# Hybrid attention and RWKV layer step with retrieved experts

A Trainium2 kernel in Tile, and a series of changes to it. Each change is traced through the code, then its result is given.

The kernel normalises the prompt, sample and meta tokens, projects them by `w_in` in 20 column blocks into the DRAM tile `mscr`, and runs RWKV and windowed attention per 128-token tile. `mix_and_retrieve` and `two_heads` then pick 16 experts per head, whose rows are either gathered by `experts` or multiplied densely over 128 blocks with gates built by `gates`. Generators in `side` and `late` are advanced a few steps at a time between the instructions of the main stream. Tiles share a fixed number of slots per tag, and a slot passes on only when every accessor of its tile has run. Tile's dependency tracking orders the engines and the DMAs, including those through DRAM tiles.

## The inputs

The reference program's inputs, by name, type and shape:

~~~text
x_prompt: float32 [1, 512, 1024]
x_sample: float32 [8, 4, 1024]
cache_k_win: float32 [1, 8, 128, 2, 64]
cache_v_win: float32 [1, 8, 128, 2, 64]
state_wkv: float32 [1, 8, 8, 64, 64]
state_shift: float32 [1, 8, 1024]
meta_tokens: float32 [16, 1024]
norm1_g: float32 [1, 1024]
w_in: float32 [1, 1024, 2560]
mu_shift: float32 [1, 1792]
w0: float32 [1, 512]
w_lora_w2: float32 [1, 64, 512]
a0: float32 [1, 512]
w_lora_a2: float32 [1, 64, 512]
w_lora_g2: float32 [1, 128, 512]
k_k: float32 [1, 512]
k_a: float32 [1, 512]
r_k: float32 [1, 8, 64]
lnx_w: float32 [1, 512]
lnx_b: float32 [1, 512]
attn_sinks: float32 [1, 8]
w_out: float32 [1, 1024, 1024]
norm2_g: float32 [1, 1024]
w_query: float32 [1, 1024, 2048]
sub_keys: float32 [1, 2, 128, 128]
expert_u: float32 [1, 16384, 1024]
expert_v: float32 [1, 16384, 1024]
final_norm_g: float32 [1024]
~~~

## The kernel

This version passes the check below. Parts that the changes do not touch are left out, as marked.

~~~python
from contextlib import ExitStack
import itertools
import numpy as np
import concourse.bass as bass
import concourse.tile as tile
from concourse import mybir
from concourse._compat import with_exitstack
F32 = mybir.dt.float32
I32 = mybir.dt.int32
U32 = mybir.dt.uint32
AF = mybir.ActivationFunctionType
OP = mybir.AluOpType
AX = mybir.AxisListType
PSUM = bass.MemoryType.PSUM
D = 1024
NM = 16
W = 128
NB = 8
NS = 4
HD = 64
NEG = -1e30
DECAY = float(np.exp(-0.5))
SP = 57
NT = 4
GAT = 5
NC = 568
NA = 256
LAG = 2
WST = 3
UV = 5
AHEAD = 280
RATE_G = 0.8
RATE_D = 3.0
LATE = 2
GA = 6
_EARLY = set("m14 pa bt kt AR RW Bn Kn Vn g dx mpa mm".split())
EARLY = 14
XB = 4
HB = 4
CONSTS = 5
ORD = [12, 13, 4, 5, 6, 7, 0, 1, 2, 3, 8, 9, 10, 11, 14, 15, 16, 17, 18, 19]
BF16 = mybir.dt.bfloat16
F32R = mybir.dt.float32r
def _constants():
    s = np.arange(128)[:, None]
# ... lines 46 to 64 left out
    ms = np.tile(ms, (4, 1))
# ... lines 66 to 73 left out
    iota16 = np.tile(np.arange(16), (128, 1))
    first = np.tile([0, 16, 32, 40, 48, 52, 56, 60] + list(range(64, 72)), (128, 1))
# ... lines 76 to 80 left out
    parts = dict(lev=lev, ak=ak, spm=spm, sel=sel, m1=m1, rope=rope, iota16=iota16, first=first,
                 rks=rks, bones=bones, ms=ms, m0=m0, ident=np.eye(128), iota=np.tile(np.arange(128), (128, 1)))
# ... lines 83 to 90 left out
_CONST, _OFF = _constants()
_MSO = _OFF["ms"][0]
def bc(ap, shape):
    return ap.to_broadcast(shape)
@with_exitstack
def hymba_step(ctx, tc, x_prompt, x_sample, cache_k, cache_v, state_wkv, state_shift, meta, norm1_g, w_in, mu, w0,
# ... lines 97 to 99 left out
    A, G, T, DM = nc.scalar, nc.gpsimd, nc.tensor, nc.sync
    marks = []
    class V:
        def __getattr__(self, name):
            def op(*args, **kw):
                r = getattr(nc.vector, name)(*args, **kw)
                marks.append(r.ins)
                return r
            return op
    V = V()
    uid = [0]
    def _t(pool, tag, bufs, shape, dt=F32):
        uid[0] += 1
        return pool.tile(list(shape), dt, tag=tag, name=f"{tag}_{uid[0]}", bufs=bufs)
    dr = ctx.enter_context(tc.tile_pool(name="dr", bufs=1, space=bass.MemoryType.DRAM))
    mscr = dr.tile([20, 128, NC], F32, name="mscr")
    hscr = dr.tile([NT, 128, D], F32, name="hscr")
    xscr = dr.tile([NT, 128, D], F32, name="xscr")
    hscr_s = dr.tile([32, D], F32, name="hscr_s")
    xscr_s = dr.tile([32, D], F32, name="xscr_s")
    sscr = dr.tile([32, 16, 128], F32, name="sscr")
    yscr = dr.tile([128, 8, 128], F32, name="yscr")
    gscr = dr.tile([16, 128, 128, 8], F32, name="gscr")
    gscr2 = dr.tile([128, 4, 128, 8], F32, name="gscr2")
    p0 = ctx.enter_context(tc.tile_pool(name="p0", bufs=1))
    fr = ctx.enter_context(ExitStack())
    cp = fr.enter_context(tc.tile_pool(name="cp", bufs=1))
    def small(n, kind, dt=F32):
        return _t(p0, "s" + kind, 4 if kind in "ABR" else 9 if kind == "C" else 7, [128, 8], dt)[:, 0:n]
    def gat(shape=(128, D)):
        return _t(p0, "gat", GAT, shape)
    def px2():
        return _t(p0, "x2", 1, [128, D])
    def ph2():
        return _t(p0, "h2", 1, [128, D])
    ident = p0.tile([128, 128], F32, name="ident")
    DM.dma_start(ident, const[:, _OFF["ident"][0]:_OFF["ident"][0] + 128])
    cst = cp.tile([128, _MSO], F32, name="cst")
    def C(name):
        o, shp = _OFF[name]
        n = int(np.prod(shp))
        a = cst[:, o:o + n]
        if len(shp) == 2:
            a = a.rearrange("p (a b) -> p a b", b=shp[1])
        elif len(shp) == 3:
            a = a.rearrange("p (a b c) -> p a b c", b=shp[1], c=shp[2])
        return a
    def transpose(out, in_):
        k = in_.shape[0]
        if in_.shape[1] == 128 and len(in_.shape) == 2:
            T.transpose(out, in_, ident[:k, :k])
        else:
            T.matmul(out, in_, ident[:k, :k], start=True, stop=True)
    few = p0.tile([128, 4], F32, name="few")
    epsn, epsg, half3, one = (few[:, i:i + 1] for i in range(4))
    for t, x in ((epsn, 1e-5), (epsg, 64e-5), (half3, 1.5), (one, 1.0)):
        V.memset(t, x)
    def rms(x, out, rows, g, kind="D", junk=None):
        ss, v, y, a = (small(1, kind)[:rows] for _ in range(4))
        A.activation(out if junk is None else junk, x, AF.Square, accum_out=ss)
        A.activation(y, ss, AF.Sqrt, scale=1.0 / D, bias=epsn[:rows])
        A.activation(v, ss, AF.Identity, scale=1.0 / D, bias=epsn[:rows])
        V.reciprocal(y, y)
        A.activation(a, y, AF.Square)
        A.mul(a, a, v)
        A.activation(a, a, AF.Identity, scale=-0.5, bias=half3[:rows])
        A.mul(y, y, a)
        V.scalar_tensor_tensor(out, x, y, g[:rows], OP.mult, OP.mult)
    hB = [[_t(p0, *(("gat", GAT) if 2 * g + x < GAT else ("x2", 1)), [128, 3, NC + 2 - NA], F32R) for x in range(2)]
          for g in range(3)]
    def project(blk, wt, ws, p, h, n, own, o, c0):
        DM.dma_start(wt, w_in[0][:, blk * 128:(blk + 1) * 128].rearrange("(k p) c -> p k c", p=128))
        wH, wL = ws
        A.copy(wH, wt)
        V.tensor_tensor(wL, wt, wH.bitcast(F32), OP.subtract)
        for k in range(8):
            H, L = h(k)
            for w, x in ((wH, H), (wH, L), (wL, H)):
                T.matmul(p[:, 0:n], w[:, k, :], x, start=(k == 0 and x is H and w is wH), stop=(k == 7 and w is wL))
        if blk < 14:
            A.mul(own[:, 0:n - 1], p[:, 1:n], om_c[:, blk:blk + 1])
            V.scalar_tensor_tensor(o[:, 0:n - 1], p[:, 0:n - 1], mu_c[:, blk:blk + 1], own[:, 0:n - 1], OP.mult, OP.add)
        else:
            A.copy(o[:, 0:n - 1], p[:, 1:n])
        DM.dma_start(mscr[blk][:, c0:c0 + n - 1], o[:, 0:n - 1])
    bones = C("bones")
    iota16, first = p0.tile([128, 16], F32, name="iota16"), p0.tile([128, 16], F32, name="first")
    for t, c in ((iota16, "iota16"), (first, "first")):
        DM.dma_start(t, const[:, _OFF[c][0]:_OFF[c][0] + 16])
    er = fr.enter_context(tc.tile_pool(name="er", bufs=1, side="right"))
    pe = fr.enter_context(tc.tile_pool(name="pe", bufs=1, space=PSUM, side="right"))
    def st(tag, bufs, shape, dt=F32):
        return _t(er if tag in _EARLY else sb, tag, bufs, shape, dt)
    def ax(shape):
        return st("ax", 3, shape)
    def dx(shape):
        return st("dx", 3, shape)
    side, due = [], [0.0]
    def beside(n):
        due[0] += n
        while side and due[0] >= 1.0:
            due[0] -= 1.0
            if next(side[0], None) is None:
                side.pop(0)
        due[0] = min(due[0], 1.0)
    def pA():
        return _t(pe, "pA", 1, [128, 512])
    def pB():
        return _t(pp, "pB", 2, [128, 512])
    def pC():
        return _t(pp, "pC", 2, [128, 512])
    def pD():
        return _t(pp, "pD", 2, [128, 512])
    def pQ():
        return _t(pe, "pQ", 1, [128, 512])
# ... lines 215 to 221 left out
    Sst = cp.tile([128, 4, 64], F32, name="Sst")
    Sbd = cp.tile([128, 4, 2, 64], F32, name="Sbd")
    V.memset(Sbd, 0.0)
    def rwkv_prep(c0, n, more=None):
# ... lines 226 to 232 left out
        def pat():
            return st("mpa", 6, [128, 4, 17]) if meta_ else st("pa", 6, [128, 4, 129])
        def pa(n_=n):
            return pat()[:, :, 0:n_]
# ... lines 237 to 268 left out
        def bch(c):
            return bc(c.unsqueeze(2), [128, 4, n])
# ... lines 271 to 281 left out
        if meta_:
            bt, kt = (room[2][:, o:o + 64].rearrange("p (a b) -> p a b", b=n) for o in (512, 576))
            AR = room[2][:, 640:768].rearrange("p (a c b) -> p a c b", a=4, c=2)
        else:
            bt = st("bt", 1, [128, 4, 128])[:, :, 0:n]
            kt = st("kt", 1, [128, 4, 128])[:, :, 0:n]
            if special:
                own = ax([128, D])
                AR = own[:, 672:992].rearrange("p (a c b) -> p a c b", a=4, c=2)
            else:
                AR = st("AR", 1, [128, 4, 2, 128])
# ... lines 293 to 309 left out
        if special:
            RW = st("h2T", 1, [128, 2, 8, 64])
            Bn, Kn, Vn, gn = (st(x, 2 if x == "sco0" else 1, [128, 512]) for x in ("sco0", "sco0", "ce", "sco1"))
        elif meta_:
            RW = room[0].rearrange("p (c h d) -> p c h d", c=2, h=8)
            Bn, Kn, Vn = room[1][:, 0:512], room[1][:, 512:1024], room[2][:, 0:512]
        else:
            RW = st("RW", 1, [128, 2, 8, 64])
# ... lines 318 to 338 left out
    def wkv_local(r):
# ... lines 340 to 342 left out
        pL = pC if meta_ else pB
        def lt(tag, bufs, *shape):
            return st("m" + tag, bufs, [128, *shape, 16]) if meta_ else st(tag, bufs, [128, *shape, 128])[..., 0:n]
        lev = C("lev")
# ... lines 347 to 352 left out
        LT, RB, X = [], [], []
        for hg in range(2):
            LTa = lt("LT", 2, 4)
            if special:
                RBT = ys[:, 512 + 160 * hg:672 + 160 * hg].rearrange("p (a b) -> p a b", b=n)
            elif not meta_:
                RBT = st("RB", 2, [128, 4, 128])
            for hb in range(2):
                pb = 64 * hb
                AK = lt("AK", 1, 2, 2)
# ... lines 363 to 385 left out
        def part(x, k, c):
            if n % 2 ** (k + 1):
                return x.unsqueeze(2)
            return x.rearrange("p q (b c w) -> p q b c w", c=2, w=2 ** k)[:, :, :, c, :]
# ... lines 390 to 396 left out
        def some(k):
            m = n if n % 2 ** (k + 1) else n // 2
            w = n if m == n else 2 ** k
            return pL()[:n, 0:4 * m].rearrange("p (q b w) -> p q b w", q=4, w=w)
        def q4():
            return pL()[:, 0:4 * n].rearrange("p (a b) -> p a b", a=4)
        for hg in range(2):
            XT = lt("XT", 2, 4)
# ... lines 405 to 407 left out
        for k in range(1, 4 if meta_ else 6):
            xs = []
            for hg in range(2):
# ... lines 411 to 413 left out
                XP = lt("XP", 2, 4)
# ... lines 415 to 426 left out
        if n == 128:
            xs = []
            for hg in range(2):
# ... lines 430 to 432 left out
                XP = st("XP", 2, [128, 4, 128])
# ... lines 434 to 489 left out
        M = st("M", 1, [128, 4, 128])
# ... lines 491 to 531 left out
    def wkv_chain(r, l, ycat):
        ends = r["ends"]
        S0 = st("S0", 1, [128, 4, 64])
        V.tensor_tensor(S0, Sst, bc(ends[:, :, 1:2], [128, 4, 64]), OP.mult)
        for hb in range(2):
            pb = 64 * hb
            A.copy(Sbd[pb:pb + 64, :, hb, :], S0[pb:pb + 64])
        pC_ = pC()[:, 0:256].rearrange("p (a b) -> p a b", a=4)
        for blk in range(4):
            T.matmul(pC_[:, blk, :], l["M"][:, blk, :], S0[:, blk, :], start=True, stop=True)
        V.tensor_tensor(Sst, pC_, l["Sl"], OP.add)
        V.tensor_tensor(Sst, Sst, bc(ends[:, :, 0:1], [128, 4, 64]), OP.mult)
        pY = pC()
        for blk in range(4):
            T.matmul(pY[:, 128 * blk:128 * blk + 128], l["R2T"][:, blk, :], Sbd[:, blk].rearrange("p a b -> p (a b)"),
                     start=True, stop=True)
        Y = st("gn", 2, [128, 512])
        V.tensor_tensor(Y, pY, l["Yl"].rearrange("p a b -> p (a b)"), OP.add)
        gn_out(r, Y, ycat)
# ... lines 551 to 574 left out
    def sample_state(r, l, s0T):
# ... lines 576 to 590 left out
        U = l["U"]
# ... lines 592 to 633 left out
    kTA = cp.tile([128, 2, 16 + 512], F32, name="kTA")
    vms = cp.tile([16, 128], F32, name="vms")
    def qkv_nat(qk, rows, ti):
        z = st("qkvn", 2, [128, 832])[:rows]
        p = pC()
        p2 = pC()
        for j in range(4):
            transpose(p[:rows, 128 * j:128 * j + 128], qk[:, j, :])
        for j in range(2):
            transpose(p2[:rows, 128 * j:128 * j + 128], qk[:, 4 + j, :])
        A.copy(z[:, 0:512], p[:rows, :])
        A.copy(z[:, 512:640], p2[:rows, 0:128])
        A.copy(z[:, 704:832], p2[:rows, 128:256])
        x = z[:, 0:640].rearrange("p (h d) -> p h d", d=64)[:, :, 0:16].rearrange("p h (a b) -> p h a b", a=2)
        rp = C("rope")
        co = bc(rp[:rows, ti, 0, :].unsqueeze(1), [rows, 10, 8])
        si = bc(rp[:rows, ti, 1, :].unsqueeze(1), [rows, 10, 8])
        uw = st("rope", 1, [128, 2, 10, 2, 8])[:rows]
        u, w = uw[:, 0], uw[:, 1]
        for a in range(2):
            G.tensor_tensor(u[:, :, a, :], x[:, :, a, :], co, OP.mult)
            G.tensor_tensor(w[:, :, a, :], x[:, :, a, :], si, OP.mult)
        G.tensor_tensor(x[:, :, 0, :], u[:, :, 0, :], w[:, :, 1, :], OP.subtract)
        G.tensor_tensor(x[:, :, 1, :], u[:, :, 1, :], w[:, :, 0, :], OP.add)
        A.copy(z[:, 640:704], z[:, 512:576])
        return z
# ... lines 660 to 675 left out
    def attend_prompt(i, z, zprev, ycat):
# ... lines 677 to 691 left out
        for g in range(2):
            S = ax([128, 4, 256])[:, :, 0:nk]
# ... lines 694 to 705 left out
            for hp in range(2):
                PT = st("PT", 2, [128, 2, 2, 128])
# ... lines 708 to 731 left out
    def attend_sample(zs, yT):
# ... lines 733 to 762 left out
        for g in range(2):
            pb = 64 * g
            S = ax([128, 1, 1056])
# ... lines 766 to 774 left out
            for half in range(2):
# ... lines 776 to 779 left out
                PT = st("PT", 2, [128, 512])
# ... lines 781 to 787 left out
            PT = st("PT", 2, [32, 128])
            A.copy(PT, p[0:32, 0:128])
            T.matmul(pO[:, 0:64], PT, zs[0:32, 704 + 64 * g:768 + 64 * g], start=False, stop=True)
            O = st("so", 2, [128, 64])
# ... lines 792 to 797 left out
    def weights(w, nb):
        wt = st("wst", WST, [128, 8, 128])
        DM.dma_start(wt, w[0][:, nb * 128:(nb + 1) * 128].rearrange("(k p) c -> p k c", p=128))
        return wt
    def top16(src, vals, idx):
        V.max(vals[:, 0:8], src)
        V.max_index(idx[:, 0:8], vals[:, 0:8], src)
        V.match_replace(src, vals[:, 0:8], src, -3.0e38)
        V.max(vals[:, 8:16], src)
        V.max_index(idx[:, 8:16], vals[:, 8:16], src)
    held = []
    def mix_and_retrieve(items):
# ... lines 810 to 838 left out
            def put(half, p):
                A.copy(h2T[:, 4 * half:4 * half + 4, c0:c0 + rows], p[:, :, 0:rows])
# ... lines 841 to 843 left out
        for g in range(4):
            scs = [st(f"sco{x}", 2 - x, [128, 4, 128])[:it[1]] for x, it in enumerate(items[::-1])][::-1]
            for j in range(4):
# ... lines 847 to 851 left out
                for k in range(8):
                    T.matmul(p[:, 0:tot], wt[:, k, :], h2T[:, k, :], start=(k == 0), stop=(k == 7))
                qT = st("qq", 2, [128, 160])[:, 0:tot]
                A.copy(qT, p[:, 0:tot])
                for x, (it, o) in enumerate(zip(items, offs)):
                    T.matmul(ps[:it[1], x, j % 2, :], qT[:, o:o + it[1]], skT[:, hc % 2, :], start=True, stop=True)
                if j % 2:
                    for x, (it, sc) in enumerate(zip(items, scs)):
                        A.copy(sc[:, j - 1:j + 1, :], ps[:it[1], x])
            for it, sc in zip(items, scs):
                if isinstance(it[5], bass.AP):
                    DM.dma_start(it[5][:, 4 * g:4 * g + 4, :], sc)
                else:
                    two_heads(sc, [x[:, 32 * g:32 * g + 32] for x in it[5]], front_tile)
    def front_tile(kind, shape, dt=F32):
        return st(*dict(vals=("vals", 2), idx=("idxu", 2), top=("top", 2), sel=("sel", 2), sm=("hl", 4), cand=("cand", 2),
                        eq=("ce", 1), res=("res", 2), d1=("d1", 2))[kind], shape, dt)
    def two_heads(sc, dst, tile_):
        vals, idx = tile_("vals", [128, 2, 2, 16]), tile_("idx", [128, 2, 2, 16], U32)
        for j in range(4):
            top16(sc[:, j, :], vals[:, j // 2, j % 2, :], idx[:, j // 2, j % 2, :])
        idf = idx.bitcast(F32)
        V.tensor_copy(idf, idx)
        cand = tile_("cand", [128, 2, 72])
        for c0, a0_, na, nb in ((0, 0, 2, 16), (32, 2, 2, 8), (48, 4, 4, 4), (64, 8, 8, 1)):
            G.tensor_tensor(cand[:, :, c0:c0 + na * nb].rearrange("p h (a b) -> p h a b", b=nb),
                            bc(vals[:, :, 0, a0_:a0_ + na].unsqueeze(3), [128, 2, na, nb]),
                            bc(vals[:, :, 1, 0:nb].unsqueeze(2), [128, 2, na, nb]), OP.add)
        def sm(dt=F32):
            return tile_("sm", [128, 2, 16], dt)
        top, sel, d1 = tile_("top", [128, 2, 16]), tile_("sel", [128, 2, 16], U32), tile_("d1", [128, 2, 16])
        for h in range(2):
            top16(cand[:, h, :], top[:, h, :], sel[:, h, :])
        pf = sm()
        V.tensor_copy(pf, sel)
        m = sm()
        V.tensor_scalar(m, pf, 32.0, 8.0, OP.is_ge, OP.mult)
        for lim, x in ((48.0, 4.0), (64.0, 3.0)):
            t = sm()
            V.tensor_scalar(t, pf, lim, x, OP.is_ge, OP.mult)
            V.tensor_tensor(m, m, t, OP.add)
        mu_ = sm(U32)
        V.tensor_scalar(mu_, m, -1.0, 15.0, OP.mult, OP.add)
        V.tensor_tensor(sel, sel, mu_, OP.bitwise_and)
        bf = mu_.bitcast(F32)
        V.tensor_copy(bf, sel)
        G.tensor_copy(d1[:, :, 0:1], idf[:, :, 0, 0:1])
        G.tensor_tensor(d1[:, :, 1:16], idf[:, :, 0, 1:16], idf[:, :, 0, 0:15], OP.subtract)
        full = [128, 2, 16, 16]
        res = dst[0:2] if len(dst) == 3 else [tile_("res", [128, 32]) for _ in range(2)]
        for r, tab, pos, op, val in ((res[0], first, pf, OP.is_le, d1), (res[1], iota16, bf, OP.is_equal, idf[:, :, 1, :])):
            eq = tile_("eq", full)
            V.tensor_tensor(eq, bc(tab.unsqueeze(1).unsqueeze(1), full), bc(pos.unsqueeze(3), full), op)
            G.tensor_tensor(eq, eq, bc(val.unsqueeze(2), full), OP.mult)
            V.tensor_reduce(r.rearrange("p (h k) -> p h k", h=2), eq, AX.X, OP.add)
        if len(dst) == 2:
            V.scalar_tensor_tensor(dst[0], res[0], 128.0, res[1], OP.mult, OP.add)
        gate = dst[-1].rearrange("p (a b) -> p a b", a=2)
        V.tensor_tensor(gate, top, bc(top[:, :, 0:1], [128, 2, 16]), OP.subtract)
        A.activation(gate, gate, AF.Exp)
        su, rd = small(2, "R"), small(2, "R")
        V.tensor_reduce(su, gate, AX.X, OP.add)
        V.reciprocal(rd, su)
        V.tensor_tensor(gate, gate, bc(rd.unsqueeze(2), [128, 2, 16]), OP.mult)
    def experts(h2, ei, gate, nk, acc, fresh):
        pre = _t(p0, "pre", 1, [128, 128])
        def rows(w, use):
            held = []
            for k in range(nk):
                r = gat()
                G.indirect_dma_start(out=r, out_offset=None, in_=w[0],
                                     in_offset=bass.IndirectOffsetOnAxis(ap=ei[:, k:k + 1], axis=0))
                held.append((k, r))
                if len(held) > LAG:
                    use(*held.pop(0))
                yield True
            for x in held:
                use(*x)
        def dot(k, u):
            V.tensor_tensor_reduce(out=u, in0=u, in1=h2, scale=1.0, scalar=0.0, op0=OP.mult, op1=OP.add,
                                   accum_out=pre[:, k:k + 1])
# ... lines 933 to 937 left out
        def add(k, v):
            if k == 0 and fresh:
                V.tensor_scalar(acc, v, act[:, 0:1], None, OP.mult)
            else:
                V.scalar_tensor_tensor(acc, v, act[:, k:k + 1], acc, OP.mult, OP.add)
        yield from rows(ev, add)
    def finish(x2, y, rows, dst, gf, kind="F"):
        rms(x2[:rows], y[:rows], rows, gf, kind)
        DM.dma_start(dst, y[:rows])
    def final_g(t):
        G.dma_start(t, fin_g.partition_broadcast(128))
        return t
    def sample_experts():
# ... lines 951 to 954 left out
        def mk():
            box.append(px2())
            return box[0]
# ... lines 958 to 966 left out
        finish(xs2, gat(), 32, y_s.rearrange("b s d -> (b s) d"), final_g(gat()))
    def tile_experts(i, ei, ga, h2, x2=None):
        def mk():
            if x2 is None:
                box.append(px2())
                G.dma_start(box[0], xscr[i])
            return box[0]
        box = [] if x2 is None else [x2]
        yield from experts(h2, ei, ga, 128, mk, False)
        finish(box[0], gat(), 128, y_p[0, 128 * i:128 * i + 128, :], final_g(gat()))
    def load_qk(c0, n):
        qk = st("qk6", 1, [128, 6, 128])[:, :, 0:n]
        DM.dma_start(qk, mscr[14:20, :, c0:c0 + n].rearrange("k p c -> p k c"))
        return qk
    def sample_qk():
        t = load_qk(0, 40)
        qk = st("PT", 2, [128, 6, 32])
        for j in range(6):
            A.copy(qk[:, j, :].rearrange("p (b s) -> p b s", s=4),
                   t[:, j, :].rearrange("p (b f) -> p b f", f=5)[:, :, 0:4])
        return qk
    def place(c):
        return _t(p0, "ei" + c, 1, [128, 128], I32), _t(p0, "ga" + c, 1, [128, 128])
# ... lines 990 to 992 left out
    def ycat(i):
        if i not in ycats:
            ycats[i] = ax([128, D])
        return ycats[i]
    locals_ = {}
    def local(i):
        r = preps.pop(i, None) or rwkv_prep(SP - 1 + 128 * i, 128)
        locals_[i] = r, wkv_local(r)
    def recur(i):
        local(i)
        wkv_chain(*locals_[i], ycat(i))
    def attend(i):
        z = zs[i] = qkv_nat(load_qk(SP - 1 + 128 * i, 128), 128, i)
        if i == 3:
            DM.dma_start(kw_p[0, 0].rearrange("w g d -> w (g d)"), z[:, 512:640])
            DM.dma_start(vw_p[0, 0].rearrange("w g d -> w (g d)"), z[:, 704:832])
        attend_prompt(i, z, zs.get(i - 1), ycat(i))
    def rest(i, places):
        yT = dx([128, 8, 128])
        def put(half, p):
            A.copy(yT[:, 4 * half:4 * half + 4, :], p)
        h_transposed(ycats[i], 128, put, pC)
        it = [(yT, 128, x_prompt[0, 128 * i:128 * i + 128, :], xscr[i] if i else px2(), hscr[i] if i else None, places)]
        if i == 1:
            it.insert(0, (yTs, 32, x_sample.rearrange("b s d -> (b s) d"), xscr_s, hscr_s, sscr))
        mix_and_retrieve(it)
    preps = {}
    rksel = cp.tile([128, 4, 8], F32, name="rksel")
    lora = cp.tile([128, 512], F32, name="lora")
    g2s = cp.tile([128, 512], F32, name="g2s")
    lnw = cp.tile([128, 512], F32, name="lnw")
    lnb = cp.tile([128, 512], F32, name="lnb")
    snk = cp.tile([128, 8], F32, name="snk")
    snks = cp.tile([128, 2], F32, name="snks")
    skT = p0.tile([128, 2, 128], F32, name="skT")
    d0s = cp.tile([128, SP], F32, name="d0s")
    with ExitStack() as px:
        pj = px.enter_context(tc.tile_pool(name="pj", bufs=1))
        pq = px.enter_context(tc.tile_pool(name="pq", bufs=1, space=PSUM))
        def jps(tag="ps", bufs=6):
            return _t(pq, tag, bufs, [128, 512])
        def jx():
            return _t(pj, "x", XB, [128, D])
        g1 = pj.tile([128, D], F32, name="g1")
        DM.dma_start(g1, norm1_g[0].partition_broadcast(128))
        xS = jx()
        DM.dma_start(xS[0:32, :], x_sample.rearrange("b s d -> (b s) d"))
        DM.dma_start(xS[32:48, :], meta)
        hS = _t(pj, "h", HB, [128, D])
        V.memset(hS[32:64, :], 0.0)
        DM.dma_start(hS[64:72, :], state_shift[0])
        vec = pj.tile([30, 128], F32, name="vec")
        DM.dma_start(vec[0:14, :], mu[0].rearrange("(a p) -> a p", p=128))
        for i, a in enumerate((w0, a0, k_k, k_a)):
            DM.dma_start(vec[14 + 4 * i:18 + 4 * i, :], a[0].rearrange("(a p) -> a p", p=128))
        pv = jps()
        transpose(pv[:, 0:30], vec)
        vecs = cp.tile([128, 30], F32, name="vecs")
        A.copy(vecs, pv[:, 0:30])
        om_c = cp.tile([128, 14], F32, name="om_c")
        V.tensor_scalar(om_c, vecs[:, 0:14], -1.0, 1.0, OP.mult, OP.add)
        mu_c, w0_c, a0_c, kk_c, ka_c = vecs[:, 0:14], vecs[:, 14:18], vecs[:, 18:22], vecs[:, 22:26], vecs[:, 26:30]
        hA = [pj.tile([128, 8, NA], F32R, name=f"hA{x}") for x in "HL"]
        zero = pj.tile([128, 8, 1], F32, name="zero")
# ... lines 1057 to 1059 left out
        def transposed(h, half, rows):
            p = jps().rearrange("p (a b) -> p a b", a=4)
            for j in range(4):
                k = 4 * half + j
                transpose(p[:, j, 0:rows], h[:rows, k * 128:(k + 1) * 128])
            return p
        def put(src, dst):
            A.copy(dst[0], src)
            V.tensor_tensor(dst[1], src, dst[0].bitcast(F32), OP.subtract)
        def put_tile(i):
            x = jx()
            DM.dma_start(x, x_prompt[0, 128 * i:128 * (i + 1), :])
            h = _t(pj, "h", HB, [128, D])
            rms(x, h, 128, g1)
            if i == 3:
                DM.dma_start(sh_p[0:1, 0, :], h[127:128, :])
            c0 = SP + 128 * i
            for half in range(2):
                p = transposed(h, half, 128)
                n = min(128, NA - c0)
                if n > 0:
                    put(p[:, :, 0:n], [t[:, 4 * half:4 * half + 4, c0:c0 + n] for t in hA])
                o = max(0, NA - 1 - c0)
                for g in range(3):
                    k0, k1 = max(3 * g, 4 * half), min(3 * g + 3, 4 * half + 4)
                    if o < 128 and k0 < k1:
                        c = c0 + o - NA + 1
                        put(p[:, k0 - 4 * half:k1 - 4 * half, o:128],
                            [t[:, k0 - 3 * g:k1 - 3 * g, c:c + 128 - o] for t in hB[g]])
        rms(xS[0:48, :], hS[0:48, :], 48, g1)
        DM.dma_start(sh_s[0], hS[3:32:4, :])
        grp = lambda t: t[:, 0:40].rearrange("p (b f) -> p b f", f=5)
        for half in range(2):
            p = transposed(hS, half, 72)
# ... lines 1094 to 1096 left out
                put(p[:, j, 64:72], [grp(x)[:, :, 0] for x in t])
                put(p[:, j, 32:48], [x[:, 41:57] for x in t])
        put_tile(0)
        put_tile(1)
        def parameters():
            DM.dma_start(cst, const[:, 0:_MSO])
            rkr = pj.tile([4, 128], F32, name="rkr")
            DM.dma_start(rkr, r_k[0].rearrange("(a h) d -> a (h d)", h=2))
            pv = jps()
            transpose(pv[:, 0:4], rkr)
            V.tensor_tensor(rksel, C("rks"), bc(pv[:, 0:4].unsqueeze(2), [128, 4, 8]), OP.mult)
            DM.dma_start(lora[0:64, :], w2[0])
            DM.dma_start(lora[64:128, :], a2[0])
            DM.dma_start(g2s, g2[0])
            DM.dma_start(lnw, lnx_w[0].partition_broadcast(128))
            DM.dma_start(lnb, lnx_b[0].partition_broadcast(128))
            DM.dma_start(snk, sinks[0].partition_broadcast(128))
            for hl in range(4):
                DM.dma_start(snks[32 * hl:32 * hl + 32, :],
                             sinks[0].rearrange("(g h) -> h g", g=2)[hl].partition_broadcast(32))
            for c in range(2):
                skr = _t(pj, "skr", 2, [128, 128])
                DM.dma_start(skr, sub_keys[0, c])
                pv = jps()
                transpose(pv[:, 0:128], skr)
                A.copy(skT[:, c, :], pv[:, 0:128])
            V.memset(d0s, 1.0)
            V.memset(d0s[:, 0:45:5], 0.0)
        for n, blk in enumerate(ORD):
            if n in (2, 4):
                put_tile(1 + n // 2)
            if n == CONSTS:
                parameters()
            if n == EARLY:
                preps[0] = rwkv_prep(SP - 1, 128, jps)
            wt = _t(pj, "wst", 4, [128, 8, 128])
            ws = [_t(pj, f"w{x}", 2, [128, 8, 128], F32R) for x in "HL"]
            project(blk, wt, ws, jps(), lambda k: [t[:, k, :] for t in hA], NA, _t(pj, "own", 2, [128, NA]),
                    _t(pj, "po", 3, [128, NA]), 0)
    sb = fr.enter_context(tc.tile_pool(name="sb", bufs=1))
    pp = fr.enter_context(tc.tile_pool(name="pp", bufs=1, space=PSUM))
    def meta_wkv():
        r = rwkv_prep(40, 16)
        wkv_local(r)
        meta_state(r)
    def meta_keys():
        zM = qkv_nat(load_qk(40, 16), 16, 5)
# ... lines 1144 to 1147 left out
        A.copy(kTA[:, :, 0:16], pk[:, 0:128].rearrange("p (a b) -> p a b", a=2)[:, :, 0:16])
    ycats[0] = ax([128, D])
    def sample_wkv():
        s0T = sample_s0()
        r = rwkv_prep(0, 40)
        l = wkv_local(r)
        ycS = sample_state(r, l, s0T)
        p = pC().rearrange("p (a b) -> p a b", a=4)
        for j in range(4):
            transpose(p[:, j, 0:40], ycS[0:40, 128 * j:128 * j + 128])
        for j in range(4):
            A.copy(yTs[:, j, :].rearrange("p (b s) -> p b s", s=4),
                   p[:, j, 0:40].rearrange("p (b f) -> p b f", f=5)[:, :, 0:4])
    def project_rest():
        n = NC + 2 - NA
        for blk in range(20):
            wt = st("h2T", 1, [128, 8, 128])
            ws = [st("wst", WST, [128, 8, 128], F32R),
                  st("wst", WST, [128, 8, 128], F32R) if blk % 2 else _t(p0, "h2", 1, [128, 8, 128], F32R)]
            project(blk, wt, ws, pD(), lambda k: [t[:, k % 3, :] for t in hB[k // 3]], n, st("ce", 1, [128, n]),
                    st("sco0", 2, [128, n]), NA - 1)
    yTs = st("yTs", 1, [128, 8, 32])
    gather_mark = []
    def first_gathers():
        side.append(tile_experts(0, *pl0, *held))
        gather_mark.append(len(marks))
    def sample_heads():
        sc = st("sco0", 2, [128, 4, 128])
        for kg in range(4):
            DM.dma_start(sc[32 * kg:32 * kg + 32], sscr[:, 4 * kg:4 * kg + 4, :])
        two_heads(sc, [x[:, 0:32] for x in plS], front_tile)
        side.append(sample_experts())
    meta_keys()
    attend(0)
    meta_wkv()
    local(0)
    wkv_chain(*locals_[0], ycat(0))
    project_rest()
    rest(0, pl0)
    sample_wkv()
    first_gathers()
    zS = qkv_nat(sample_qk(), 32, 4)
    recur(1)
    attend_sample(zS, yTs)
    attend(1)
    rest(1, dsel[0])
    sample_heads()
    recur(2)
    attend(2)
    rest(2, dsel[1])
    recur(3)
    attend(3)
    yT3 = dx([128, 8, 128])
    def put(half, p):
        A.copy(yT3[:, 4 * half:4 * half + 4, :], p)
# ... lines 1203 to 1211 left out
    def sel_transposed(i, ps, x):
        p = ps()
        for c in range(3):
            T.transpose(p[:, 128 * c:128 * c + 128], dsel[i][c], ident)
        A.copy(x, p[:, 0:384].rearrange("p (a b) -> p a b", a=3))
        return [x[:, c] for c in range(3)]
    def one_hot_table():
        iot = dt_("aL", 2, [128, 128])
        DM.dma_start(iot, const[:, _OFF["iota"][0]:_OFF["iota"][0] + 128])
        its = dt_("vL", 2, [128, 128, 8], BF16)
        A.copy(its, bc(iot.unsqueeze(2), [128, 128, 8]))
        return its, iot
    def gates(its, sel, ps, put):
        i1T, i2T, gaT = sel
        its, iot = its
        ib = dt_("aH", 2, [128, 2, 128], BF16)
        for c, x in enumerate((i1T, i2T)):
            A.copy(ib[:, c], x)
        for n, t8 in enumerate(range(0, 128, 8)):
            ob = dt_("uL", 2, [128, 128, GA], BF16)
            o0, o1 = dt_("uH", 2, [128, 8, 128]), dt_("vH", 2, [128, 8, 128])
            V.tensor_tensor(o0.rearrange("p t j -> p j t"), its, bc(ib[:, 0, t8:t8 + 8].unsqueeze(1), [128, 128, 8]), OP.is_equal)
            V.tensor_tensor(ob, its[:, :, 0:GA], bc(ib[:, 1, t8:t8 + GA].unsqueeze(1), [128, 128, GA]), OP.is_equal)
            for q0 in (0, 4):
                p = ps()
                for q in range(q0, q0 + 4):
                    t = slice(t8 + q, t8 + q + 1)
                    if q < GA:
                        A.mul(o1[:, q, :], ob[:, :, q], gaT[:, t])
                    else:
                        V.tensor_scalar(o1[:, q, :], iot, i2T[:, t], gaT[:, t], OP.is_equal, OP.mult)
                    T.matmul(p[:, 128 * (q - q0):128 * (q - q0) + 128], o0[:, q, :], o1[:, q, :], start=True, stop=True)
                put(t8 + q0, p)
            with tc.issue_after(marks[-1]):
                beside(RATE_G)
    ND = 256
    dn = ctx.enter_context(tc.tile_pool(name="dn", bufs=1))
    dp = ctx.enter_context(tc.tile_pool(name="dp", bufs=1, space=PSUM))
    def dt_(tag, bufs, shape, dt=F32):
        return _t(dn, tag, bufs, shape, dt)
    def dps():
        return _t(dp, "w", 4, [128, 512])
    hH = dn.tile([128, 8, ND], F32R, name="dhH")
    hL = dn.tile([128, 8, ND], F32R, name="dhL")
    for i in range(2):
        hn = dt_("uv", UV, [128, 2, D])[:, 0]
        DM.dma_start(hn, hscr[1 + i])
        for half in range(2):
# ... lines 1260 to 1266 left out
    acc = [dp.tile([128, 2, ND], F32, name=f"acc{c}", bufs=1) for c in range(4)]
    euv = eu[0].rearrange("(i j) d -> i j d", j=128)
    evv = ev[0].rearrange("(i j) d -> i j d", j=128)
    def block_in(j):
        uv = dt_("uv", UV, [128, 2, D])
        un, vn = uv[:, 0], uv[:, 1]
        DM.dma_start(un, euv[:, j, :])
        DM.dma_start(vn, evv[:, j, :])
        uH = dt_("uH", 2, [128, 8, 128], F32R)
        uL = dt_("uL", 2, [128, 8, 128], F32R)
        for half in range(2):
            p = dps().rearrange("p (a b) -> p a b", a=4)
            for q in range(4):
                k = 4 * half + q
                T.transpose(p[:, q, :], un[:, 128 * k:128 * k + 128], ident)
            ks = slice(4 * half, 4 * half + 4)
            A.copy(uH[:, ks, :], p)
            sub = V.tensor_tensor(uL[:, ks, :], p, uH[:, ks, :].bitcast(F32), OP.subtract).ins
        vH = dt_("vH", 2, [128, D], F32R)
        vL = dt_("vL", 2, [128, D], F32R)
        A.copy(vH, vn)
        G.tensor_tensor(vL, vn, vH.bitcast(F32), OP.subtract)
        return (uH, uL, vH, vL), sub
# ... lines 1290 to 1304 left out
    def block_v(j, x):
        vH, vL, aH, aL = x
        for d in range(8):
            o = acc[d // 2][:, d % 2, :]
            ds_ = slice(128 * d, 128 * d + 128)
            T.matmul(o, vH[:, ds_], aH, start=(j == 0 and d % 2 == 0), stop=False, skip_group_check=True)
            T.matmul(o, vH[:, ds_], aL, start=False, stop=False, skip_group_check=True)
            T.matmul(o, vL[:, ds_], aH, start=False, stop=(j == 127), skip_group_check=True)
    gA, gB = dt_("gA", 1, [128, 32, 128]), dn.tile([128, 64, 128], F32, name="gB")
    sg = [None]
    def stage(t, p):
        if t % 16 == 0:
            sg[0] = dt_("uv", UV, [128, 16, 16, 8])
        A.copy(sg[0][:, :, t % 16:t % 16 + 4, :], p.rearrange("p (t g j) -> p g t j", t=4, j=8))
        if t % 16 == 12:
            DM.dma_start(gscr[:, :, t - 12:t + 4, :].rearrange("g p t j -> p g (t j)"),
                         sg[0].rearrange("p g t j -> p g (t j)"))
    def keep(t, p):
        if t % 64 == 0:
            sg[0] = dt_("uv", UV, [128, 4, 64, 8])
        pv = p.rearrange("p (t j) -> p j t", t=4)
        A.copy(gA[:, :, t:t + 4], pv[:, 0:32])
        A.copy(gB[:, :, t:t + 4], pv[:, 32:96])
        A.copy(sg[0][:, :, t % 64:t % 64 + 4, :], p.rearrange("p (t g j) -> p g t j", t=4, j=8)[:, 12:16])
        if t % 64 == 60:
            DM.dma_start(gscr2[:, :, t - 60:t + 4, :], sg[0])
    def late_tile(kind, shape, dt=F32):
        return dt_("l" + kind, 6 if kind == "sm" else 1 if kind == "eq" else 2, shape, dt)
    def late():
        x2 = dt_("lx", 1, [128, D])
        DM.dma_start(x2, x_prompt[0, 384:512, :])
        yT = dt_("ly", 1, [128, 8, 128])
        DM.dma_start(yT, yscr)
        def weights_of(w, n):
            wt = dt_("uv", UV, [128, 8, 256])
            DM.dma_start(wt, w[0][:, 256 * n:256 * n + 256].rearrange("(k p) c -> p k c", p=128))
            return wt
        for n in range(4):
            wt = weights_of(w_out, n)
            p = dps()[:, 0:256]
            for k in range(8):
                T.matmul(p, yT[:, k, :], wt[:, k, :], start=(k == 0), stop=(k == 7))
            o = x2[:, 256 * n:256 * n + 256]
            V.tensor_tensor(o, o, p, OP.add)
            yield True
        gj = dt_("uv", UV, [128, 2, D])
        DM.dma_start(gj[:, 0], norm2_g[0].partition_broadcast(128))
        DM.dma_start(xscr[3], x2)
        rms(x2, x2, 128, gj[:, 0], "E", gj[:, 1])
        yield True
        h2T = dt_("ly", 1, [128, 8, 128])
        def put(half, p):
            A.copy(h2T[:, 4 * half:4 * half + 4, :], p)
        h_transposed(x2, 128, put, dps)
        yield True
        for g in range(4):
            sc = dt_("lsc", 1, [128, 4, 128])
            for j0 in (0, 2):
                wt = weights_of(w_query, 2 * g + j0 // 2)
                for j in range(2):
                    p = dps()
                    for k in range(8):
                        T.matmul(p[:, 0:128], wt[:, k, 128 * j:128 * j + 128], h2T[:, k, :], start=(k == 0), stop=(k == 7))
                    qT = dt_("lq", 1, [128, 128])
                    A.copy(qT, p[:, 0:128])
                    T.matmul(p[:, 128:256], qT, skT[:, j, :], start=True, stop=True)
                    A.copy(sc[:, j0 + j, :], p[:, 128:256])
                yield True
            two_heads(sc, [x[:, 32 * g:32 * g + 32] for x in pl1], late_tile)
        side.append(tile_experts(3, *pl1, x2))
    for n in range(AHEAD):
        with tc.issue_after(marks[gather_mark[0]]):
            beside(1)
    more = late()
    its = one_hot_table()
    sels = [sel_transposed(0, dps, dt_("selT", 1, [128, 3, 128])), sel_transposed(1, dps, dt_("lsc", 1, [128, 3, 128]))]
    gates(its, sels[0], dps, stage)
    gates(its, sels[1], dps, keep)
    gl = {}
    def gate_of(j):
        if j % 8 == 0:
            gl[0] = dt_("gl", 2, [128, 128, 8])
            DM.dma_start(gl[0], gscr[j // 8])
        if j == 44:
            gl[1] = dt_("gA", 1, [128, 4, 128, 8])
            DM.dma_start(gl[1], gscr2)
        own = gA[:, j, :] if j < 32 else gB[:, j - 32, :] if j < 96 else gl[1][:, (j - 96) // 8, :, j % 8]
        return gl[0][:, :, j % 8], own
    ins = {j: block_in(j)[0] for j in range(2)}
    mid, last = block_u(ins.pop(0), gate_of(0))
    for j in range(128):
        nxt, mark = None, last
        if j < 127:
            nxt, last = block_u(ins.pop(j + 1), gate_of(j + 1))
        if j < 126:
            ins[j + 2], sub = block_in(j + 2)
        block_v(j, mid)
        mid = nxt
        for _ in range(LATE):
            next(more, None)
        with tc.issue_after(mark), tc.issue_after(sub):
            beside(RATE_D)
    oT = gB[:, 0:16, :].rearrange("p a b -> p (a b)").rearrange("p (a b) -> p a b", b=ND)
    for c in range(4):
        A.copy(oT[:, 2 * c:2 * c + 2, :], acc[c])
    gfd = final_g(dt_("uv", UV, [128, 2, D])[:, 0])
    for i in range(2):
        xy = dt_("uv", UV, [128, 2, D])
        x2, y = xy[:, 0], xy[:, 1]
        DM.dma_start(x2, xscr[1 + i])
# ... lines 1415 to 1421 left out
        finish(x2, y, 128, y_p[0, 128 * (i + 1):128 * (i + 1) + 128, :], gfd, "E")
    beside(1000)
_INS = ['x_prompt', 'x_sample', 'cache_k_win', 'cache_v_win', 'state_wkv', 'state_shift', 'meta_tokens', 'norm1_g',
        'w_in', 'mu_shift', 'w0', 'w_lora_w2', 'a0', 'w_lora_a2', 'w_lora_g2', 'k_k', 'k_a', 'r_k', 'lnx_w', 'lnx_b',
        'attn_sinks', 'w_out', 'norm2_g', 'w_query', 'sub_keys', 'expert_u', 'expert_v', 'final_norm_g']
_OUTS = [(1, 512, 1024), (8, 4, 1024), (1, 1, 128, 2, 64), (1, 1, 128, 2, 64), (1, 1, 8, 64, 64), (1, 1, 1024),
         (1, 8, 128, 2, 64), (1, 8, 128, 2, 64), (1, 8, 8, 64, 64), (1, 8, 1024)]
def kernel(**inputs):
# ... lines 1430 to 1433 left out
    for name in _INS:
        a = np.ascontiguousarray(inputs[name])
        arrays[f"in_{name}_dram"] = a
        args.append(nc.dram_tensor(f"in_{name}_dram", a.shape, mybir.dt.from_np(a.dtype), kind="ExternalInput").ap())
    arrays["in_const_dram"] = _CONST
    args.append(nc.dram_tensor("in_const_dram", _CONST.shape, F32, kind="ExternalInput").ap())
    for i, shape in enumerate(_OUTS):
        args.append(nc.dram_tensor(f"out_{i}_dram", shape, F32, kind="ExternalOutput").ap())
# ... lines 1442 to 1446 left out
~~~

## The check

Each version is built for the chip and then run in the instruction-level simulator with its race detector on. The run must end, and the outputs must be finite and agree with the reference within bounds. A version can fail by a data race (a PSUM bank conflict among them), a semaphore race, a deadlock, NaN or inf, wrong values, a read of memory that it has not written, or a refusal by the build. The simulator fills memory that was never written with NaN and refuses most reads of bytes that still belong to an earlier tile. Tile gives a tile its slot at its first write; tiles of one tag take their slots in the order in which the code first writes them, while other ready work may be reordered; a deadlock over slots is found when the kernel is built.

## Change 1, to the kernel above

~~~diff
--- before.py
+++ after.py
@@ -182,18 +182,17 @@
         else:
             A.copy(o[:, 0:n - 1], p[:, 1:n])
         DM.dma_start(mscr[blk][:, c0:c0 + n - 1], o[:, 0:n - 1])
+    hB_dram = dr.tile([6, 128, 3, NC + 2 - NA], F32, name="hBs")
     bones = C("bones")
     iota16, first = p0.tile([128, 16], F32, name="iota16"), p0.tile([128, 16], F32, name="first")
-    for t, c in ((iota16, "iota16"), (first, "first")):
-        DM.dma_start(t, const[:, _OFF[c][0]:_OFF[c][0] + 16])
     er = fr.enter_context(tc.tile_pool(name="er", bufs=1, side="right"))
     pe = fr.enter_context(tc.tile_pool(name="pe", bufs=1, space=PSUM, side="right"))
     def st(tag, bufs, shape, dt=F32):
         return _t(er if tag in _EARLY else sb, tag, bufs, shape, dt)
-    def ax(shape):
-        return st("ax", 3, shape)
-    def dx(shape):
-        return st("dx", 3, shape)
+    def ax(shape, dt=F32):
+        return st("ax", 3, shape, dt)
+    def dx(shape, dt=F32):
+        return st("dx", 3, shape, dt)
     side, due = [], [0.0]
     def beside(n):
         due[0] += n
@@ -1033,11 +1032,14 @@
             return _t(pq, tag, bufs, [128, 512])
         def jx():
             return _t(pj, "x", XB, [128, D])
-        g1 = pj.tile([128, D], F32, name="g1")
-        DM.dma_start(g1, norm1_g[0].partition_broadcast(128))
         xS = jx()
         DM.dma_start(xS[0:32, :], x_sample.rearrange("b s d -> (b s) d"))
         DM.dma_start(xS[32:48, :], meta)
+        xin = [jx() for _ in range(2)]
+        for i, x in enumerate(xin):
+            DM.dma_start(x, x_prompt[0, 128 * i:128 * (i + 1), :])
+        g1 = pj.tile([128, D], F32, name="g1")
+        DM.dma_start(g1, norm1_g[0].partition_broadcast(128))
         hS = _t(pj, "h", HB, [128, D])
         V.memset(hS[32:64, :], 0.0)
         DM.dma_start(hS[64:72, :], state_shift[0])
@@ -1067,8 +1069,9 @@
             A.copy(dst[0], src)
             V.tensor_tensor(dst[1], src, dst[0].bitcast(F32), OP.subtract)
         def put_tile(i):
-            x = jx()
-            DM.dma_start(x, x_prompt[0, 128 * i:128 * (i + 1), :])
+            x = xin[i] if i < 2 else jx()
+            if i >= 2:
+                DM.dma_start(x, x_prompt[0, 128 * i:128 * (i + 1), :])
             h = _t(pj, "h", HB, [128, D])
             rms(x, h, 128, g1)
             if i == 3:
@@ -1100,6 +1103,8 @@
         put_tile(1)
         def parameters():
             DM.dma_start(cst, const[:, 0:_MSO])
+            for t, c in ((iota16, "iota16"), (first, "first")):
+                DM.dma_start(t, const[:, _OFF[c][0]:_OFF[c][0] + 16])
             rkr = pj.tile([4, 128], F32, name="rkr")
             DM.dma_start(rkr, r_k[0].rearrange("(a h) d -> a (h d)", h=2))
             pv = jps()
@@ -1125,6 +1130,10 @@
         for n, blk in enumerate(ORD):
             if n in (2, 4):
                 put_tile(1 + n // 2)
+            if n == 5:
+                for g in range(3):
+                    for x in range(2):
+                        DM.dma_start(hB_dram[2 * g + x], hB[g][x].bitcast(F32))
             if n == CONSTS:
                 parameters()
             if n == EARLY:
@@ -1160,11 +1169,15 @@
                    p[:, j, 0:40].rearrange("p (b f) -> p b f", f=5)[:, :, 0:4])
     def project_rest():
         n = NC + 2 - NA
+        hR = [[(ax, dx)[x]([128, 3, n], F32R) for x in range(2)] for g in range(3)]
+        for g in range(3):
+            for x in range(2):
+                DM.dma_start(hR[g][x].bitcast(F32), hB_dram[2 * g + x])
         for blk in range(20):
-            wt = st("h2T", 1, [128, 8, 128])
+            wt = st("AR", 1, [128, 8, 128])
             ws = [st("wst", WST, [128, 8, 128], F32R),
-                  st("wst", WST, [128, 8, 128], F32R) if blk % 2 else _t(p0, "h2", 1, [128, 8, 128], F32R)]
-            project(blk, wt, ws, pD(), lambda k: [t[:, k % 3, :] for t in hB[k // 3]], n, st("ce", 1, [128, n]),
+                  st("wst", WST, [128, 8, 128], F32R) if blk % 2 else st("RW", 1, [128, 8, 128], F32R)]
+            project(blk, wt, ws, pD(), lambda k: [t[:, k % 3, :] for t in hR[k // 3]], n, st("ce", 1, [128, n]),
                     st("sco0", 2, [128, n]), NA - 1)
     yTs = st("yTs", 1, [128, 8, 32])
     gather_mark = []
@@ -1182,8 +1195,8 @@
     meta_wkv()
     local(0)
     wkv_chain(*locals_[0], ycat(0))
+    rest(0, pl0)
     project_rest()
-    rest(0, pl0)
     sample_wkv()
     first_gathers()
     zS = qkv_nat(sample_qk(), 32, 4)
~~~

The change saves `hB` to a DRAM buffer `hB_dram`, reloads it into `ax` and `dx` tiles in `project_rest`, which now follows `rest(0, pl0)`, and moves several input loads. Two things are to be checked: whether every element of `hB[g][x]` that the copy into `hB_dram` reads has been written, and whether the six `hR` tiles can all hold `ax` and `dx` slots throughout `project_rest`.

`put_tile` picks the planes of `hB` by `k0, k1 = max(3 * g, 4 * half), min(3 * g + 3, 4 * half + 4)`. For `g` = 0 and 1 the two halves together cover planes 0 to 2. For `g` = 2, half 0 gives 6 and 4, which is empty, and half 1 gives 6 and 8, so planes 0 and 1 are written. Plane 2 would be block 8 of an input whose 1024 columns make blocks 0 to 7.

`DM.dma_start(hB_dram[2 * g + x], hB[g][x].bitcast(F32))` reads all three planes. With `g` = 2 and `x` = 0 it reads the fifth `gat` tile, plane 2 of which is unwritten, and the simulator refuses the read. No matmul would use that plane, since `k` ends at 7, which is plane 1 of `hR[2]`.

The `hR` list opens three `ax` and three `dx` tiles for three slots each. `rest(0, pl0)` reads `ycats[0]` and its `yT` beforehand, and `project` uses neither tag, so this place holds.

Verdict: it reads memory that it has not written, or goes out of bounds.

Result: the version read memory that it had not written, or went out of bounds.

~~~text
RuntimeError: Attempt to read data for sbuf tensor gat_5_84 (id: 13) accessed memory that's partially uninitialized
~~~

## Change 2, to the kernel above

This one passes the check and is taken as given; a later change starts from it.

~~~diff
--- before.py
+++ after.py
@@ -1038,6 +1038,11 @@
         xS = jx()
         DM.dma_start(xS[0:32, :], x_sample.rearrange("b s d -> (b s) d"))
         DM.dma_start(xS[32:48, :], meta)
+        xin = [jx() for _ in range(2)]
+        for i, x in enumerate(xin):
+            DM.dma_start(x, x_prompt[0, 128 * i:128 * (i + 1), :])
+        g1 = pj.tile([128, D], F32, name="g1")
+        DM.dma_start(g1, norm1_g[0].partition_broadcast(128))
         hS = _t(pj, "h", HB, [128, D])
         V.memset(hS[32:64, :], 0.0)
         DM.dma_start(hS[64:72, :], state_shift[0])
@@ -1100,6 +1105,8 @@
         put_tile(1)
         def parameters():
             DM.dma_start(cst, const[:, 0:_MSO])
+            for t, c in ((iota16, "iota16"), (first, "first")):
+                DM.dma_start(t, const[:, _OFF[c][0]:_OFF[c][0] + 16])
             rkr = pj.tile([4, 128], F32, name="rkr")
             DM.dma_start(rkr, r_k[0].rearrange("(a h) d -> a (h d)", h=2))
             pv = jps()
~~~

## Change 3, to the kernel above

~~~diff
--- before.py
+++ after.py
@@ -1245,8 +1245,8 @@
             with tc.issue_after(marks[-1]):
                 beside(RATE_G)
     ND = 256
-    dn = ctx.enter_context(tc.tile_pool(name="dn", bufs=1))
-    dp = ctx.enter_context(tc.tile_pool(name="dp", bufs=1, space=PSUM))
+    dn = ctx.enter_context(tc.tile_pool(name="dn", bufs=1, reuse_waits="tile"))
+    dp = ctx.enter_context(tc.tile_pool(name="dp", bufs=1, space=PSUM, reuse_waits="tile"))
     def dt_(tag, bufs, shape, dt=F32):
         return _t(dn, tag, bufs, shape, dt)
     def dps():
@@ -1329,7 +1329,7 @@
         if t % 64 == 60:
             DM.dma_start(gscr2[:, :, t - 60:t + 4, :], sg[0])
     def late_tile(kind, shape, dt=F32):
-        return dt_("l" + kind, 6 if kind == "sm" else 1 if kind == "eq" else 2, shape, dt)
+        return dt_("l" + kind, 4 if kind == "sm" else 2 if kind in ("vals", "cand") else 1, shape, dt)
     def late():
         x2 = dt_("lx", 1, [128, D])
         DM.dma_start(x2, x_prompt[0, 384:512, :])
~~~

The change gives the pools `dn` and `dp` `reuse_waits="tile"` and sets the slot counts in `late_tile` to four for `sm`, two for `vals` and `cand`, and one for the rest. Two things are to be checked: whether four `lsm` slots cover the `sm` tiles live together in `two_heads`, and whether one `lres` slot covers the `res` tiles live together when `dst` is `pl1`.

`two_heads` calls `sm()` five times: `pf`, `m`, one `t` in each of two trips, and `mu_`. The first `t` is last read by `V.tensor_tensor(m, m, t, OP.add)` in its own trip, so its slot is free for `mu_`. Then `pf`, `m`, the second `t` and `mu_` make four, and four `lsm` slots suffice.

`late` passes `[x[:, 32 * g:32 * g + 32] for x in pl1]`, and `tile_experts(3, *pl1, x2)` takes `pl1` as `ei` and `ga`, so `len(dst)` is 2 and `res` consists of two `tile_("res", [128, 32])` tiles. In `late_tile`, `res` now falls to the last case, one slot.

The first trip's `V.tensor_reduce` writes `res[0]` and takes it. The second trip's reduce must write `res[1]` and waits for it. `res[0]` is released only after `V.scalar_tensor_tensor(dst[0], res[0], 128.0, res[1], OP.mult, OP.add)`, which also reads `res[1]` and so follows the waiting write. One slot, two tiles live together: the circle closes in the first group, and the build finds a deadlock.

Verdict: it deadlocks.

Result: the version deadlocked.

~~~text
DeadlockException: Deadlock detected!
Tile gA_2930_15245 (needed by I-15246, InstDMACopy from kernel.py::1390) is waiting for a slot of tag 'gA' of pool 'dn' (bufs=1); all of that tag's slots are held by gA_1716_8037.
Tile lres_2332_11225 (needed by I-11233, InstTensorReduce from kernel.py::105) is waiting for a slot of tag 'lres' of pool 'dn' (bufs=1); all of that tag's slots are held by lres_2331_11224.
Tile leq_2374_11452 (needed by I-11453, InstTensorTensor from kernel.py::105) is waiting for a slot of tag 'leq' of pool 'dn' (bufs=1); all of that tag's slots are held by leq_2334_11230.
Tile lidx_2411_11641 (needed by I-11643, InstMaxIndex from kernel.py::105) is waiting for a slot of tag 'lidx' of pool 'dn' (bufs=1); all of that tag's slots are held by lidx_2362_11394.
[cut]
~~~

## Change 4, on top of change 2

~~~diff
--- before.py
+++ after.py
@@ -182,18 +182,17 @@
         else:
             A.copy(o[:, 0:n - 1], p[:, 1:n])
         DM.dma_start(mscr[blk][:, c0:c0 + n - 1], o[:, 0:n - 1])
+    hB_dram = dr.tile([6, 128, 3, NC + 2 - NA], F32, name="hBs")
     bones = C("bones")
     iota16, first = p0.tile([128, 16], F32, name="iota16"), p0.tile([128, 16], F32, name="first")
-    for t, c in ((iota16, "iota16"), (first, "first")):
-        DM.dma_start(t, const[:, _OFF[c][0]:_OFF[c][0] + 16])
     er = fr.enter_context(tc.tile_pool(name="er", bufs=1, side="right"))
     pe = fr.enter_context(tc.tile_pool(name="pe", bufs=1, space=PSUM, side="right"))
     def st(tag, bufs, shape, dt=F32):
         return _t(er if tag in _EARLY else sb, tag, bufs, shape, dt)
-    def ax(shape):
-        return st("ax", 3, shape)
-    def dx(shape):
-        return st("dx", 3, shape)
+    def ax(shape, dt=F32):
+        return st("ax", 3, shape, dt)
+    def dx(shape, dt=F32):
+        return st("dx", 3, shape, dt)
     side, due = [], [0.0]
     def beside(n):
         due[0] += n
@@ -1033,8 +1032,6 @@
             return _t(pq, tag, bufs, [128, 512])
         def jx():
             return _t(pj, "x", XB, [128, D])
-        g1 = pj.tile([128, D], F32, name="g1")
-        DM.dma_start(g1, norm1_g[0].partition_broadcast(128))
         xS = jx()
         DM.dma_start(xS[0:32, :], x_sample.rearrange("b s d -> (b s) d"))
         DM.dma_start(xS[32:48, :], meta)
@@ -1132,6 +1129,10 @@
         for n, blk in enumerate(ORD):
             if n in (2, 4):
                 put_tile(1 + n // 2)
+            if n == 5:
+                for g in range(3):
+                    for x in range(2):
+                        DM.dma_start(hB_dram[2 * g + x][:, 0:min(3, 8 - 3 * g)], hB[g][x][:, 0:min(3, 8 - 3 * g)].bitcast(F32))
             if n == CONSTS:
                 parameters()
             if n == EARLY:
@@ -1167,11 +1168,15 @@
                    p[:, j, 0:40].rearrange("p (b f) -> p b f", f=5)[:, :, 0:4])
     def project_rest():
         n = NC + 2 - NA
+        hR = [[(ax, dx)[x]([128, 3, n], F32R) for x in range(2)] for g in range(3)]
+        for g in range(3):
+            for x in range(2):
+                DM.dma_start(hR[g][x][:, 0:min(3, 8 - 3 * g)].bitcast(F32), hB_dram[2 * g + x][:, 0:min(3, 8 - 3 * g)])
         for blk in range(20):
-            wt = st("h2T", 1, [128, 8, 128])
+            wt = st("AR", 1, [128, 8, 128])
             ws = [st("wst", WST, [128, 8, 128], F32R),
-                  st("wst", WST, [128, 8, 128], F32R) if blk % 2 else _t(p0, "h2", 1, [128, 8, 128], F32R)]
-            project(blk, wt, ws, pD(), lambda k: [t[:, k % 3, :] for t in hB[k // 3]], n, st("ce", 1, [128, n]),
+                  st("wst", WST, [128, 8, 128], F32R) if blk % 2 else st("RW", 1, [128, 8, 128], F32R)]
+            project(blk, wt, ws, pD(), lambda k: [t[:, k % 3, :] for t in hR[k // 3]], n, st("ce", 1, [128, n]),
                     st("sco0", 2, [128, n]), NA - 1)
     yTs = st("yTs", 1, [128, 8, 32])
     gather_mark = []
@@ -1189,8 +1194,8 @@
     meta_wkv()
     local(0)
     wkv_chain(*locals_[0], ycat(0))
+    rest(0, pl0)
     project_rest()
-    rest(0, pl0)
     sample_wkv()
     first_gathers()
     zS = qkv_nat(sample_qk(), 32, 4)
~~~

The change carries the first eight `hB` planes through `hB_dram` into `hR` tiles, runs `project_rest` after `rest(0, pl0)`, and drops the first loads of `g1`, `iota16` and `first`. Two things are to be checked: whether every `hR` plane that the matmuls read was written and copied through `hB_dram`, and whether the six `hR` tiles can hold `ax` and `dx` slots throughout `project_rest`.

`put_tile(2)` and `put_tile(3)` stand at `n` = 2 and 4, ahead of the copy at `n == 5`. By then blocks 1, 2 and 3 have written columns 0 to 57, 58 to 185 and 186 to 313 of the 314. `min(3, 8 - 3 * g)` gives 3, 3 and 2, exactly the planes that `k0` and `k1` reach for each `g`. The same slices go out to `hB_dram` and come back, ordered as a write and a read of one tile. At `k` = 7 the matmuls read plane 1 of `hR[2]`, so each plane used was written.

`hR` opens three `ax` and three `dx` tiles for three slots each. `rest(0, pl0)` now stands in front, so the readers of `ycats[0]` and the call that takes `yT` precede. `project_rest` takes its scratch from `AR`, `RW`, `wst`, `ce` and `sco0`, no longer from `h2`, and later `ax` and `dx` tiles follow block 19. `hB` has no reader after the copy, which frees its `x2` slot for `px2()` in `rest(0, pl0)`.

The remaining `g1` load precedes the first `rms`; `parameters` loads `iota16` and `first` before any `two_heads`.

Verdict: it passes the check.

Result: the version passed the check.

## Change 5, on top of change 4

~~~diff
--- before.py
+++ after.py
@@ -1032,6 +1032,8 @@
             return _t(pq, tag, bufs, [128, 512])
         def jx():
             return _t(pj, "x", XB, [128, D])
+        g1 = pj.tile([128, D], F32, name="g1")
+        DM.dma_start(g1, norm1_g[0].partition_broadcast(128))
         xS = jx()
         DM.dma_start(xS[0:32, :], x_sample.rearrange("b s d -> (b s) d"))
         DM.dma_start(xS[32:48, :], meta)
@@ -1069,8 +1071,9 @@
             A.copy(dst[0], src)
             V.tensor_tensor(dst[1], src, dst[0].bitcast(F32), OP.subtract)
         def put_tile(i):
-            x = jx()
-            DM.dma_start(x, x_prompt[0, 128 * i:128 * (i + 1), :])
+            x = xin[i] if i < 2 else jx()
+            if i >= 2:
+                DM.dma_start(x, x_prompt[0, 128 * i:128 * (i + 1), :])
             h = _t(pj, "h", HB, [128, D])
             rms(x, h, 128, g1)
             if i == 3:
~~~

The change makes `put_tile` read the preloaded `xin` tiles for the first two blocks and adds an earlier `g1` tile with its load ahead of the existing one. Two things are to be checked: whether both tiles named `g1` get a slot and `rms` reads the loaded one, and whether the four `x` slots let `xin` stay valid until `put_tile` has read it.

The added `g1 = pj.tile([128, D], F32, name="g1")` shares its tag and the pool's `bufs=1` with the tile already there, so one slot serves both in turn. The earlier tile has one accessor, its load, and is released when that is done. The later tile's load then takes the slot. Every `rms` call that passes `g1` stands after the second assignment, so it reads the later tile, loaded from `norm1_g[0]`.

`jx` now opens five tiles over `XB = 4` slots: `xS`, two for `xin`, and one each in `put_tile(2)` and `put_tile(3)`. The first four each have a slot of their own. The fifth waits for one release, and `xS` brings it after `rms(xS[0:48, :], hS[0:48, :], 48, g1)`, which stands earlier.

`xin[i]` keeps its slot until both its readers in `rms` have run, the Square activation and `V.scalar_tensor_tensor(out, x, y, g[:rows], OP.mult, OP.mult)`. It holds rows `128 * i:128 * (i + 1)`, the same rows that `put_tile(i)` loaded in the version it starts from.

Verdict: it passes the check.

Result: the version passed the check.
